# A change to a kernel

A Trainium2 kernel in raw Bass. Each change is traced through the code before it is run; then its result is given, and at the end why.

## The inputs

From the reference program:

~~~python
D_MODEL = 1024
BATCH = 1
SEQ = 512
DEPTH = 1
DEC_BATCH = 1
DEC_SEQ = 64
PAST_LEN = 256
EPS = 1e-6
F32 = jnp.float32
CHUNK = 64
N_PAST_CHUNKS = 8
BAND = (N_PAST_CHUNKS + 1) * CHUNK
WINDOW = N_PAST_CHUNKS * CHUNK
H_A = 8
DH_A = 64
WIDTH_A = H_A * DH_A
REL_CLIP = 128
H_B = 4
DK_B = 32
DV_B = 64
WIDTH_B = H_B * DV_B
GATE_RANK = 16
GATE_TAU = 16.0
H_C = 4
P_C = 64
WIDTH_C = H_C * P_C
N_GROUPS_C = 2
D_STATE = 64
CONV_W = 4
CONV_CH = WIDTH_C + 2 * N_GROUPS_C * D_STATE
D_MIX = WIDTH_A + WIDTH_B + WIDTH_C
IN_SPLIT = (WIDTH_A, WIDTH_A, WIDTH_A,
            H_B * DK_B, H_B * DK_B, WIDTH_B, GATE_RANK, WIDTH_B,
            WIDTH_C, CONV_CH, H_C)
IN_COLS = sum(IN_SPLIT)
N_EXPERT_GROUPS = 4
EXPERTS_PER_GROUP = 4
N_EXPERTS = N_EXPERT_GROUPS * EXPERTS_PER_GROUP
TOP_K_IN_GROUP = 2
D_EXPERT = 256
kernel_name = 'hybrid_streaming_encoder_step'
~~~

The reference program's inputs, by name, type and shape:

~~~text
x_prompt: float32 [1, 512, 1024]
x_sample: float32 [1, 64, 1024]
cache_k_a: float32 [1, 1, 256, 8, 64]
cache_v_a: float32 [1, 1, 256, 8, 64]
state_gla: float32 [1, 1, 4, 32, 64]
state_conv: float32 [1, 1, 3, 512]
state_ssm: float32 [1, 1, 4, 64, 64]
norm1_w: float32 [1, 1024]
w_in: float32 [1, 1024, 3092]
rel_bias_table: float32 [1, 8, 257]
gla_w_gate_up: float32 [1, 16, 128]
gla_b_gate: float32 [1, 128]
gla_norm_w: float32 [1, 64]
ssm_conv_w: float32 [1, 4, 512]
ssm_conv_b: float32 [1, 512]
ssm_dt_bias: float32 [1, 4]
ssm_a_log: float32 [1, 4]
ssm_d: float32 [1, 4]
ssm_norm_w: float32 [1, 256]
w_out: float32 [1, 1024, 1024]
norm2_w: float32 [1, 1024]
router_group_w: float32 [1, 1024, 4]
router_group_b: float32 [1, 4]
router_expert_w: float32 [1, 1024, 16]
router_expert_b: float32 [1, 16]
exp_w_gate: float32 [1, 16, 1024, 256]
exp_w_up: float32 [1, 16, 1024, 256]
exp_w_down: float32 [1, 16, 256, 1024]
final_norm_w: float32 [1024]
~~~

## The kernel

This version passes the check below. Parts that the changes do not touch are left out, as marked.

~~~python
from contextlib import ExitStack
import concourse.bass as bass
import numpy as np
from concourse import mybir
from concourse.alu_op_type import AluOpType as ALU
ACT = mybir.ActivationFunctionType
AX = mybir.AxisListType
F32 = mybir.dt.float32
I32 = mybir.dt.int32
U32 = mybir.dt.uint32
BF16 = mybir.dt.bfloat16
P = 128
def encoder_layer(nc, ins, outs):
    (x_prompt, x_sample, cache_k, cache_v, state_gla, state_conv, state_ssm, norm1_w, w_in, rel_table,
     gate_up, b_gate, gla_norm_w, conv_w, conv_b, dt_bias, a_log, d_skip, ssm_norm_w, w_out, norm2_w,
     rg_w, rg_b, re_w, re_b, exp_gate, exp_up, exp_down, final_w) = ins
    (y_prompt, y_sample, o_pk, o_pv, o_pg, o_pc, o_ps, o_sk, o_sv, o_sg, o_sc, o_ss) = outs
    D = x_prompt.shape[2]
    SEQ, DEC = x_prompt.shape[1], x_sample.shape[1]
    KD = D // P
    NT = SEQ // P + 1
    TOK = SEQ + DEC
    ROWS = [P] * (NT - 1) + [DEC]
    T0 = [P * i for i in range(NT)]
    HA, DH = cache_k.shape[3], cache_k.shape[4]
    WA = HA * DH
# ... lines 27 to 30 left out
    NE, _, FE = exp_gate.shape[1:]
    NG = rg_w.shape[2]
# ... lines 33 to 37 left out
    CAP = P
# ... lines 39 to 53 left out
    with ExitStack() as ctx:
        sems = {}
        def S(name):
            if name not in sems:
                sems[name] = ctx.enter_context(nc.semaphore(name))
            return sems[name]
        place = [0]
        def sb(name, shape, dt=F32, at=None):
            size = int(np.prod(shape[1:])) * mybir.dt.size(dt)
            size += (-size) % 32
            if at is None:
                at = place[0]
                place[0] += size
            return nc.alloc_sbuf_tensor_at(name, shape, dt, offset=base + at), at, at + size
# ... lines 68 to 70 left out
        wring, _, _ = sb("weight_ring", [P, NSLOT, KD * SLOT_W])
        down, down_at, down_end = sb("down_ring", [P, 2, FE // P * D])
        ident, _, _ = sb("ident", [P, P])
        triu, _, _ = sb("triu", [P, P])
        striu, _, _ = sb("striu", [P, P])
        ones, _, _ = sb("ones", [P, P])
        par, _, _ = sb("params_T", [P, 64])
        small, _, _ = sb("small", [P, 256])
        hT, hT_at, hT_end = sb("hT", [P, KD, TOK])
        mixT, mixT_at, e = sb("mixT", [P, KD, TOK])
        cso, _, e = sb("conv_state_out", [4, 2, CH], at=mixT_at)
        sto, _, e = sb("ssd_state_out", [PC, 2, 2 * P], at=e)
        assert e <= mixT_at + 4 * WA // P * TOK
        iot, _, e = sb("iota", [P, 2, P], I32, at=mixT_at + 4 * WA // P * TOK)
        lvf, _, e = sb("level_compare", [P, 3, P], at=e)
        prow, _, e = sb("params_rows", [64, P], at=e)
        gth, _, e = sb("gates_tanh", [P, 2, 512], at=e)
        assert e <= mixT_at + 4 * KD * TOK
        stage, stage_at, _ = sb("stage", [P, 2, D])
        mixer_at = place[0]
        kB, _, _ = sb("gla_kT", [P, TOK])
        qB, _, _ = sb("gla_qT", [P, TOK])
        bcum, _, _ = sb("gla_b", [P, TOK])
        wup, _, _ = sb("gla_w_up", [RANK, HB * DK])
        qbd, _, _ = sb("gla_q_blocks", [P, HB, P])
        qE, _, _ = sb("gla_q_decayed", [P, 2, HB, P])
        kE, _, _ = sb("gla_k_decayed", [P, 2, P])
        dif, _, _ = sb("gla_exponents", [P, 2, P])
        att, _, _ = sb("gla_scores", [P, HB, P])
        qs, _, _ = sb("gla_q_from_start", [P, P])
        kd, _, _ = sb("gla_k_to_end", [P, P])
        kdn, _, _ = sb("gla_k_to_end_nat", [P, P])
        Sg, _, _ = sb("gla_state", [P, 2, HB, DV])
        bv, _, _ = sb("gla_v", [P, NT, HB * DV])
        ogz, _, _ = sb("gates", [P, NT, HB * DV + HC * PC])
        lmask, _, _ = sb("level_masks", [P, 8, P], mybir.dt.uint8)
        gv, _, _ = sb("gla_o", [P, HB * DV])
        gt, _, _ = sb("gla_o_tmp", [P, HB * DV])
        xpre, _, e = sb("conv_in", [P, CH // P, TOK + 6], at=down_at)
# ... lines 110 to 115 stand in the diff
        xdt, _, _ = sb("ssd_x_dt", [P, HC, PC])
        xw, _, _ = sb("ssd_x_w", [P, HC, PC])
        xD, _, _ = sb("ssd_x_skip", [P, HC, PC])
        hst, _, _ = sb("ssd_state", [P, 2, 2, PC])
        yv, _, _ = sb("ssd_y", [P, HC * PC])
        yt, _, _ = sb("ssd_tmp", [P, HC * PC])
        xc, xc_at, xc_end = sb("conv_out", [P, CH // P, TOK + 4])
        ckT, _, e = sb("att_cached_kT", [P, WA // P, PAST], at=xc_at)
        cv, _, e = sb("att_cached_v", [P, PAST // P, WA], at=e)
        assert e <= xc_end
        qT, qT_at, _ = sb("att_qT", [P, WA // P, TOK])
        kT, kT_at, kT_end = sb("att_kT", [P, WA // P, TOK])
        V, _, _ = sb("att_v", [P, NT, WA])
        mixer_end = place[0]
        rtab, _, _ = sb("bias_table", [HA, 2 * CLIP + 1], at=qT_at)
        xrel, _, e = sb("bias_table_long", [HA, 384], at=qT_at + 1056)
        gtmp, _, e = sb("gla_tmp", [P, 2, TOK], at=kT_at)
        lrT, _, e = sb("gla_lowrank", [RANK, TOK], at=e)
        assert e <= kT_end
        bias, _, e = sb("att_bias", [P, HA, 2 * P], at=hT_at)
        Pm, _, e = sb("att_p", [P, 2, 512], at=e)
# ... lines 137 to 159 stand in the diff
        moe_end = e
        rw, _, _ = sb("router_w", [P, KD, NG + NE])
        rb, _, _ = sb("router_b", [P, NG + NE])
        desc, _, _ = sb("router_order", [P, 4])
        ebase, _, _ = sb("expert_base", [P, NE])
        ri, _, _ = sb("router_index", [P, 64], I32)
        slot_i, _, _ = sb("slot_iota_i", [P, CAP], I32)
        slot_f, _, _ = sb("slot_iota", [P, CAP])
        zmap, _, _ = sb("zero_map", [P, ROUNDS * SPAN // P], I32)
        dtw, _, _ = sb("dt_work", [P, 10, NT * HC])
        assert moe_end <= mixer_end, (moe_end, mixer_end)
        assert base + place[0] <= nc.sbuf_usable_end
        A_SSQ, A_MS, A_RS, A_MH = 0, 8, 16, 24
# ... lines 173 to 180 left out
        bank = [ctx.enter_context(nc.psum_tensor(f"bank{b}", [P, 512], F32)) for b in range(8)]
        relpos_d = nc.dram_tensor("relative_bias", [HA, 384], F32, kind="Internal").ap()
        h2_d = nc.dram_tensor("h2_rows", [TOK, D], F32, kind="Internal").ap()
        map_d = nc.dram_tensor("slot_tokens", [ROUNDS * SPAN, 1], I32, kind="Internal").ap()
        y_d = nc.dram_tensor("slot_outputs", [ROUNDS * SPAN, D], F32, kind="Internal").ap()
# ... lines 186 to 190 left out
        def tile_x(i, lo=0, hi=None):
            hi = D if hi is None else hi
            return x_prompt[0, T0[i]:T0[i] + P, lo:hi] if i < NT - 1 else x_sample[0, :, lo:hi]
        groups = [(C_BQ, 512), (C_LR, RANK + 512), (C_XBC, CH), (C_Q, WA), (C_K, WA), (C_V, WA)]
        G_B, G_LR, G_XBC, G_Q, G_K, G_V, G_WO0, G_WO1, G_EXP = range(9)
        def ring(g, width):
            return wring[:, g % NSLOT, 0:KD * width].rearrange("p (k c) -> p k c", k=KD)
        def w_done(g):
# ... lines 199 to 204 stand in the diff
        def seq(i):
            return i // (NT - 1)
        def nkeys(i):
            return T0[i] + P if i < NT - 1 else PAST + DEC
        def cols(i):
            c = T0[i] + (3 if i == NT - 1 else 0)
            return slice(c, c + ROWS[i])
        lev_key = [("lev", i, n) for i in range(NT) for n in range(len(levels(i)) - 1)]
        n_lev = [sum(len(levels(j)) for j in range(i)) for i in range(NT + 1)]
        def full(eng, key):
            b, n, _ = fills[key]
            eng.wait_ge(S(f"bank{b}_full"), n)
            return bank[b]
        def filled(eng, key):
            full(eng, key)
        def drained(eng, key):
            b, _, n = fills[key]
            eng.wait_ge(S(f"bank{b}_free"), n)
        def free(ins, key):
            ins.then_inc(S(f"bank{fills[key][0]}_free"), 1)
        @block.tensor
        def _(pe):
            mm, tr = nc.tensor.matmul, nc.tensor.transpose
            def fill(key, b):
                if count[b] > 0:
                    pe.wait_ge(S(f"bank{b}_free"), count[b])
                count[b] += 1
                full_count[b] += 1
                fills[key] = (b, full_count[b], count[b])
                return bank[b]
            def done(ins, key):
                ins.then_inc(S(f"bank{fills[key][0]}_full"), 1)
# ... lines 237 to 239 left out
            done(tr(o[:, 0:NPAR], prow[0:NPAR, :], ident[0:NPAR, 0:NPAR]), "par")
# ... lines 241 to 264 left out
            def landed(g):
                pe.wait_ge(S(f"w{g % NSLOT}_in"), w_done(g))
# ... lines 267 to 447 left out
            pe.wait_ge(S("conv_out"), 4)
            pe.wait_ge(S("zeroed"), 1)
# ... lines 450 to 475 left out
            def scores(n):
                i, h = divmod(n, HA)
                r, j, p0 = ROWS[i], h // 2, (h % 2) * DH
                if n == (NT - 1) * HA:
                    pe.wait_ge(S("cached_v_in"), 16)
                q = qT[p0:p0 + DH, j, T0[i]:T0[i] + r]
                o = fill(("S", n), 4 + h % 2)
                if i < NT - 1:
                    last = mm(o[0:r, 0:nkeys(i)], q, kT[p0:p0 + DH, j, 0:nkeys(i)], start=True, stop=True)
                else:
                    mm(o[0:r, 0:PAST], q, ckT[p0:p0 + DH, j, :], start=True, stop=True)
                    last = mm(o[0:r, PAST:PAST + DEC], q, kT[p0:p0 + DH, j, SEQ:TOK], start=True, stop=True)
                done(last, ("S", n))
            def weigh(n):
                i, h = divmod(n, HA)
# ... lines 491 to 495 left out
                for c, w_ in blocks:
                    last = tr(o[0:w_, (c // P) * r:(c // P) * r + r], Pm[0:r, n % 2, c:c + w_], ident[0:r, 0:r])
                done(last, ("PT", n))
            def values(n):
                i, h = divmod(n, HA)
# ... lines 501 to 507 left out
                for c, w_ in blocks:
                    b = c // P
                    if i < NT - 1:
                        v = V[0:w_, b, h * DH:(h + 1) * DH]
                    else:
                        v = cv[0:w_, b, h * DH:(h + 1) * DH] if c < PAST else V[0:w_, NT - 1, h * DH:(h + 1) * DH]
                    last = mm(bank[i % 2][0:r, h * DH:(h + 1) * DH], PT[0:w_, n % 2, b * r:(b + 1) * r], v,
                              start=(b == 0), stop=(b == len(blocks) - 1))
                last.then_inc(S("pv"), 1)
# ... lines 517 to 572 stand in the diff
                r = ROWS[i]
                for j in range(i):
                    mm(o[0:r, i * NE:(i + 1) * NE], ones_b[:, 0:r], picked[:, j, :], start=(j == 0), stop=False)
                last = mm(o[0:r, i * NE:(i + 1) * NE], before_b[0:r, 0:r], picked[0:r, i, :], start=(i == 0), stop=True)
            done(last, "pos")
            o = fill("tot", 2)
            for i in range(NT):
                r = ROWS[i]
                last = mm(o[:, 0:NE], ones_b[0:r, :], picked[0:r, i, :], start=(i == 0), stop=(i == NT - 1))
            done(last, "tot")
            def expert_ids(e):
# ... lines 584 to 587 left out
                for i in range(NT):
                    r = ROWS[i]
                    last = mm(o[:, 0:2], onehot[0:r, e % 2, i, :], tokid[0:r, i, :], start=(i == 0), stop=(i == NT - 1))
                done(last, ("ids", e))
            def expert_in(e):
                pe.wait_ge(S(f"xg{e % 2}_in"), 16 * (e // 2 + 1))
                for hf in range(2):
                    o = fill(("xgT", e, hf), hf)
                    for k in range(4):
                        last = tr(o[:, k * CAP:(k + 1) * CAP], xg[:, e % 2, (4 * hf + k) * P:(4 * hf + k + 1) * P], ident[:, :])
                    done(last, ("xgT", e, hf))
            def expert_up(e):
                g = G_EXP + e
                pe.wait_ge(S(f"w{g % NSLOT}_in"), w_done(g))
                drained(pe, ("xgT", e, 0))
                drained(pe, ("xgT", e, 1))
                w = wring[:, g % NSLOT, 0:2 * KD * FE].rearrange("p (u k f) -> p k u f", u=2, k=KD)
                o = fill(("gu", e), 2 + e % 2)
                for k in range(KD):
                    last = mm(o[:, :], xgT[:, e % 2, k, :], w[:, k], start=(k == 0), stop=(k == KD - 1))
# ... lines 608 to 614 left out
            def expert_down(e):
                drained(pe, ("hT", e))
                pe.wait_ge(S(f"down{e % 2}_in"), 16 * (e // 2 + 1))
# ... lines 618 to 667 left out
        def _(sp):
            def load(dst, src, sem):
                sp.dma_start(dst, src).then_inc(S(sem), 16)
# ... lines 671 to 684 left out
            for i in range(2, NT):
                filled(sp, ("xT", i - 2, 1))
                load(stage[0:ROWS[i], i % 2, :], tile_x(i), f"x{i % 2}_in")
            load(rtab[:, :], rel_table[0], "table_in")
            bc = lambda a, r: a.broadcast_to([P, r])
            load(small[:, A_AL:A_AL + HC], bc(a_log, HC), "ssd_params_in")
            load(small[:, A_DTB:A_DTB + HC], bc(dt_bias, HC), "ssd_params_in")
            load(small[:, A_D:A_D + HC], bc(d_skip, HC), "ssd_params_in")
            load(wup[:, :], gate_up[0], "wup_in")
            for h in range(HC):
                at = (2 * (h % 2) + h // 2) * NS
                load(yt[0:PC, at:at + NS], state_ssm[0, 0, h], "state_in")
            for g in (1, 2):
                c, w = groups[g]
                load(ring(g, w), w_in[0, :, c:c + w].rearrange("(k p) c -> p k c", p=P), f"w{g}_in")
            sp.wait_ge(S("zeroed"), 1)
            for h in range(HB):
                load(Sg[h * DK:(h + 1) * DK, 1, h, :], state_gla[0, 0, h], "gla_state_in")
            load(map_d.rearrange("(p c) one -> p (c one)", p=P), zmap[:, :], "map_zero")
            load(rw[:, :, 0:NG], rg_w[0].rearrange("(k p) c -> p k c", p=P), "router_w_in")
            load(rw[:, :, NG:NG + NE], re_w[0].rearrange("(k p) c -> p k c", p=P), "router_w_in")
            load(rb[:, 0:NG], bc(rg_b, NG), "router_b_in")
            load(rb[:, NG:NG + NE], bc(re_b, NE), "router_b_in")
            filled(sp, ("xT", NT - 1, 1))
            load(stage[:, :, 0:WA], cache_k[0, 0].rearrange("(c p) h d -> p c (h d)", p=P), "cached_k_in")
            last_use = {G_B: ("bv", NT - 1), G_LR: ("ogz", NT - 1), G_XBC: ("xbc", 3, 1), G_Q: ("q", 7), G_K: ("k", 7),
                        G_V: ("v", NT - 1), G_WO0: ("wo", NT - 1, 0), G_WO1: ("wo", NT - 1, 1)}
            for g in (G_Q, G_K, G_V, G_WO0, G_WO1):
                filled(sp, last_use[g - NSLOT])
                src = (w_in[0, :, groups[g][0]:groups[g][0] + WA] if g <= G_V
                       else w_out[0, :, (g - G_WO0) * 512:(g - G_WO0 + 1) * 512])
                load(ring(g, 512), src.rearrange("(k p) c -> p k c", p=P), f"w{g % NSLOT}_in")
            sp.wait_ge(S("bias_in"), 16)
            sp.wait_ge(S("cached_v_in"), 16)
            drained(sp, ("goT", NT - 1))
            drained(sp, ("syT", NT - 1))
            drained(sp, ("stT", 1))
            sp.wait_ge(S("states_out"), 16 * (2 * HB + 4 + 2))
            for i in range(NT):
# ... lines 724 to 741 stand in the diff
            with sp.If(fullest > CAP):
                with sp.Fori(0, MORE) as t:
                    dst = wring[:, 0, 0:2 * KD * FE].rearrange("p (u k f) -> p u k f", u=2, k=KD)
                    e = t % NE
                    for u, w in ((0, exp_gate), (1, exp_up)):
                        sp.dma_start(dst[:, u], w[0, bass.ds(e, 1)].rearrange("o (k p) f -> p (o k) f", p=P)
                                     ).then_inc(S("more_w"), 16)
                    sp.dma_start(down[:, 0, :].rearrange("p (j d) -> p j d", j=FE // P),
                                 exp_down[0, bass.ds(e, 1)].rearrange("o (j p) d -> p (o j) d", p=P)
                                 ).then_inc(S("more_w"), 16)
                    sp.wait_ge(S("more_y"), t + 1)
                    sp.sem_inc(S("more_y_seen"), 1)
            sp.nop()
        @block.gpsimd
        def _(pool):
            chain = [0]
            def link(ins):
                chain[0] += 1
                ins.then_inc(S("pool_chain"), 1)
                pool.wait_ge(S("pool_chain"), chain[0])
            g = nc.gpsimd
            link(g.memset(ones[:, :], 1.0))
            link(g.affine_select(out=triu[:, :], in_=ones[:, :], pattern=[[1, P]], compare_op=ALU.is_ge, fill=0.0,
                                 base=0, channel_multiplier=-1))
            link(g.affine_select(out=striu[:, :], in_=ones[:, :], pattern=[[1, P]], compare_op=ALU.is_gt, fill=0.0,
                                 base=0, channel_multiplier=-1))
            g.tensor_tensor(ident[:, :], triu[:, :], striu[:, :], ALU.subtract).then_inc(S("consts"), 1)
# ... lines 769 to 782 left out
            g.iota(ri[:, 40:44], pattern=[[-1, 4]], base=4, channel_multiplier=0).then_inc(S("zeroed"), 1)
            pool.wait_ge(S("zeroed"), 1)
            def inv_rms(col, out, n, rows, need, count, sem):
# ... lines 786 to 831 left out
            for e in range(NE):
# ... lines 833 to 835 left out
                g.indirect_dma_start(out=xg[:, e % 2, :], out_offset=None, in_=h2_d,
                                     in_offset=bass.IndirectOffsetOnAxis(ap=ri[:, 16 + e:17 + e].bitcast(U32), axis=0)
                                     ).then_inc(S(f"xg{e % 2}_in"), 16)
            def combine(slots):
                for i in range(NT):
# ... lines 841 to 843 left out
                    for k, dst in ((0, xg[0:r, i % 2, :]), (1, xgT[0:r, i % 2, :, :].rearrange("p k c -> p (k c)"))):
                        index = ri[0:r, k * NT + i:k * NT + i + 1].bitcast(U32)
                        g.indirect_dma_start(out=dst, out_offset=None, in_=slots,
                                             in_offset=bass.IndirectOffsetOnAxis(ap=index, axis=0)
                                             ).then_inc(S(f"yg{i % 2}_in"), 16)
# ... lines 849 to 856 left out
            with pool.If(fullest > CAP):
                pool.wait_ge(S("slots"), 1)
                pool.wait_ge(S("map_zero"), 16)
                for k in range(2):
                    for i in range(NT):
                        r = ROWS[i]
                        index = ri[0:r, k * NT + i:k * NT + i + 1].bitcast(U32)
                        g.indirect_dma_start(out=map_d, out_offset=bass.IndirectOffsetOnAxis(ap=index, axis=0),
                                             in_=ri[0:r, 32 + i:33 + i], in_offset=None).then_inc(S("map_written"), 16)
                pool.wait_ge(S("map_written"), 16 * 2 * NT)
                with pool.Fori(0, MORE) as t:
                    g.dma_start(ri[:, 61:62], map_d[bass.ds(t * CAP + SPAN, CAP), :]).then_inc(S("more_ids"), 16)
# ... lines 869 to 880 left out
        def _(act):
            a = nc.scalar.activation
            own = [0]
            def link(ins):
                own[0] += 1
                ins.then_inc(S("act_chain"), 1)
                act.wait_ge(S("act_chain"), own[0])
            def store(dst, src, sem):
                act.dma_start(dst, src).then_inc(S(sem), 16)
            def squares(i, rows, src, dump, sem):
                if i:
                    act.wait_ge(S(sem), i)
                a(dump, src, ACT.Square, accum_out=small[0:rows, A_SSQ + i:A_SSQ + i + 1]).then_inc(S(sem), 1)
            full(act, "par")
            free(a(par[:, 0:NPAR], bank[4][:, 0:NPAR], ACT.Copy), "par")
            for i in range(NT):
                r = ROWS[i]
                act.wait_ge(S(f"x{i % 2}_in"), 16 * (i // 2 + 1))
# ... lines 899 to 906 left out
            act.wait_ge(S("zeroed"), 1)
# ... lines 908 to 934 left out
            a(xpre[:, :, SEQ + 3:SEQ + 6], par[:, GCS:GCS + 12].rearrange("p (t j) -> p j t", j=4),
              ACT.Copy).then_inc(S("conv_state_placed"), 1)
            moved = [0]
            def move(key):
# ... lines 939 to 952 left out
                else:
                    dst = o_pk[0, 0, at] if n < NT - 1 else o_sk[0, 0]
                    src, sem = stage[0:r, n % 2, WA:2 * WA], f"k_out{n % 2}"
# ... lines 956 to 959 left out
                store(dst.rearrange("t h d -> t (h d)"), src, sem)
# ... lines 961 to 968 left out
            def tanh(j):
                act.wait_ge(S("conv_sum"), j + 1)
                if j:
                    act.wait_ge(S("conv_out"), j)
# ... lines 973 to 987 left out
            for i in range(NT):
# ... lines 989 to 1009 left out
                free(a(xnat[0:r, :], bank[2][0:r, 0:3 * P], ACT.Copy), ("xn", i))
# ... lines 1011 to 1018 left out
                free(a(kdn[0:r, :], bank[1][0:r, 0:P], ACT.Copy), ("kdT", i))
                full_mix(("go", i))
                free(a(gv[0:r, :], bank[7][0:r, 0:HB * DV], ACT.Copy), ("go", i))
                for key, b, c, kt in ((("goT", i), 7, (GGN, GGN), WA // P), (("syT", i), 2, (GSN, GSN + 1), WA // P + 2)):
                    full_mix(key)
                    a(mixT[:, kt, t0:t1], bank[b][:, 0:r], ACT.Copy, scale=par[:, c[0]:c[0] + 1])
                    free(a(mixT[:, kt + 1, t0:t1], bank[b][:, r:2 * r], ACT.Copy, scale=par[:, c[1]:c[1] + 1]), key)
                if i >= NT - 2:
                    s = seq(i)
                    drained(act, ("gkv", i))
                    for h in range(HB):
                        store((o_pg, o_sg)[s][0, 0, h], Sg[h * DK:(h + 1) * DK, s, h, :], "states_out")
            for s in range(2):
                full_mix(("stT", s))
                free(a(sto[:, s, :], bank[2][0:PC, 0:2 * P], ACT.Copy), ("stT", s))
                drained(act, ("stT", s))
                o = (o_ps, o_ss)[s][0, 0].rearrange("(g j) p n -> j p g n", j=2)
                for j in range(2):
                    store(o[j], sto[:, s, j * P:(j + 1) * P].rearrange("p (g n) -> p g n", g=2), "states_out")
            filled(act, ("stT", 1))
            act.dma_start(cv[:, :, :], cache_v[0, 0].rearrange("(c p) h d -> p c (h d)", p=P)).then_inc(S("cached_v_in"), 16)
            for c in range(PAST // P):
# ... lines 1041 to 1048 stand in the diff
                    act.wait_ge(S("negmax"), n + 1)
                    if n >= 2:
                        filled(act, ("PT", n - 2))
# ... lines 1052 to 1058 stand in the diff
                    full(act, ("PT", m))
                    if m >= 2:
                        act.wait_ge(S("pv"), m - 1)
                    src, nb, rest = bank[6 + m % 2], nk // P, nk % P
# ... lines 1063 to 1078 stand in the diff
            a(rt[:, R_V, :, 0:1], rt[:, R_V, :, 0:1], ACT.Exp).then_inc(S("router_exp"), 1)
            for e in range(-1, NE + 1):
                if 0 <= e < NE:
                    full(act, ("gu", e))
                    if e >= 2:
                        drained(act, ("gu", e - 2))
                    a(sg[:, e % 2, :], bank[2 + e % 2][:, 0:FE], ACT.Silu).then_inc(S("silu"), 1)
                if e >= 1:
                    d = e - 1
                    full(act, ("hT", d))
                    free(a(hidT[:, d % 2, :, :],
                           bank[4 + d % 2][:, 0:FE // P * CAP].rearrange("p (j c) -> p j c", j=FE // P), ACT.Copy),
                         ("hT", d))
                if e + 1 < NE:
                    full(act, ("xgT", e + 1, 0))
                    free(a(xgT[:, (e + 1) % 2, 0:4, :], bank[0][:, :].rearrange("p (k c) -> p k c", k=4), ACT.Copy),
                         ("xgT", e + 1, 0))
                if e >= 1:
                    if d >= 2:
                        act.wait_ge(S(f"y_out{d % 2}"), 16 * (d // 2))
                    full(act, ("ye", d, 0))
                    free(a(ye[:, d % 2, 0:512], bank[6][:, :], ACT.Copy), ("ye", d, 0))
                    drained(act, ("ye", d, 0))
                    drained(act, ("ye", d, 1))
                    store(y_d[d * CAP:(d + 1) * CAP, :], ye[:, d % 2, :], f"y_out{d % 2}")
            act.wait_ge(S("max_count"), 1)
            fullest = act.value_load(ri[0:1, 60:61], min_val=0, max_val=TOK)
            act.wait_ge(S("y_out0"), 16 * (NE // 2))
            act.wait_ge(S("y_out1"), 16 * (NE // 2))
            with act.If(fullest > CAP):
                with act.Fori(0, MORE) as t:
                    act.wait_ge(S("more_turned"), t + 1)
                    a(xgT[:, 0, 0:4, :], bank[0][:, :].rearrange("p (k c) -> p k c", k=4), ACT.Copy)
                    a(xgT[:, 0, 4:8, :], bank[1][:, :].rearrange("p (k c) -> p k c", k=4), ACT.Copy).then_inc(S("more_xT"), 1)
                    act.wait_ge(S("more_up"), t + 1)
                    a(sg[:, 0, :], bank[2][:, 0:FE], ACT.Silu).then_inc(S("more_silu"), 1)
                    act.wait_ge(S("more_hidden_turned"), t + 1)
                    a(hidT[:, 0, :, :], bank[4][:, 0:FE // P * CAP].rearrange("p (j c) -> p j c", j=FE // P),
                      ACT.Copy).then_inc(S("more_hiddenT"), 1)
                    act.wait_ge(S("more_down"), t + 1)
                    a(ye[:, 0, 0:512], bank[6][:, :], ACT.Copy)
                    a(ye[:, 0, 512:1024], bank[7][:, :], ACT.Copy).then_inc(S("more_y"), 1)
# ... lines 1121 to 1142 left out
        def _(dve):
            v = nc.vector
            chain = [0]
            def link(ins):
                chain[0] += 1
                ins.then_inc(S("dve_chain"), 1)
                dve.wait_ge(S("dve_chain"), chain[0])
            def col(c, n=1, rows=P):
                return small[0:rows, c:c + n]
            def mean(ssq, ms, n, rows, over, sem):
                v.tensor_scalar(col(ms, n, rows), col(ssq, n, rows), 1.0 / over, EPS, ALU.mult, ALU.add).then_inc(S(sem), 1)
# ... lines 1154 to 1197 left out
            v.tensor_scalar(dtw[:, 3, :], dtw[:, 2, :], 1.0, None, ALU.add).then_inc(S("dt_w"), 1)
# ... lines 1199 to 1209 left out
            v.tensor_tensor(col(A_A, NT * HC).rearrange("p (i h) -> p i h", i=NT),
                            col(A_DT, NT * HC).rearrange("p (i h) -> p i h", i=NT),
                            col(A_NA, HC).unsqueeze(1).broadcast_to([P, NT, HC]), ALU.mult).then_inc(S("a_ready"), 1)
            for i in range(NT):
                r = ROWS[i]
                dve.wait_ge(S("gates_tanh"), i + 1)
                v.scalar_tensor_tensor(out=ogz[0:r, i, :], in0=gth[0:r, i % 2, :], scalar=1.0, in1=ogz[0:r, i, :],
                                       op0=ALU.add, op1=ALU.mult).then_inc(S("gates"), 1)
# ... lines 1218 to 1224 left out
            for i in range(NT):
                r = ROWS[i]
                v.tensor_tensor_scan(bcum[:, T0[i]:T0[i] + r], ones[:, 0:r], gtmp[:, 0, T0[i]:T0[i] + r], 0.0,
                                     ALU.mult, ALU.add).then_inc(S("gla_b"), 1)
# ... lines 1229 to 1231 left out
            def conv_silu(j):
                dve.wait_ge(S("conv_tanh"), j + 1)
                v.scalar_tensor_tensor(out=xc[:, j, 0:L], in0=thx[:, 0:L], scalar=1.0, in1=ctmp[:, j % 2, 0:L],
                                       op0=ALU.add, op1=ALU.mult).then_inc(S("conv_out"), 1)
            for j in range(4):
# ... lines 1237 to 1241 left out
                if j >= 2:
                    dve.wait_ge(S("conv_out"), j - 1)
# ... lines 1244 to 1257 left out
            for i in range(NT):
# ... lines 1259 to 1315 left out
                v.tensor_tensor(col(A_W, HC, r), col(A_W, HC, r), col(A_DT + i * HC, HC, r), ALU.mult).then_inc(S("ssd_w"), 1)
# ... lines 1317 to 1338 left out
                v.tensor_tensor(yt[0:r, :], yt[0:r, :], xD[0:r, :, :].rearrange("p h c -> p (h c)"),
                                ALU.add).then_inc(S("ssd_sum"), 1)
# ... lines 1341 to 1347 left out
                mean(A_YS, A_YS, 2, r, HC * PC // 2, "ssd_mean")
                drained(dve, ("go", i))
                link(v.tensor_tensor(gt[0:r, :], gv[0:r, :], gv[0:r, :], ALU.mult))
                link(v.tensor_reduce(col(A_GS, HB, r), gt[0:r, :].rearrange("p (h c) -> p h c", h=HB), AX.X, ALU.add))
                mean(A_GS, A_GS, HB, r, DV, "gla_mean")
                o = full(dve, ("gkv", i))
                for h in range(HB):
                    p0, p1 = h * DK, (h + 1) * DK
                    ins = v.scalar_tensor_tensor(out=Sg[p0:p1, seq(i), h, :], in0=Sg[p0:p1, seq(i), h, :],
                                                 scalar=small[p0:p1, A_EBL:A_EBL + 1], in1=o[p0:p1, h * DV:(h + 1) * DV],
                                                 op0=ALU.mult, op1=ALU.add)
                free(ins, ("gkv", i))
                dve.wait_ge(S("gla_rms"), i + 1)
                link(v.tensor_tensor(gv[0:r, :].rearrange("p (h c) -> p h c", h=HB),
                                     gv[0:r, :].rearrange("p (h c) -> p h c", h=HB),
                                     col(A_GR, HB, r).unsqueeze(2).broadcast_to([r, HB, DV]), ALU.mult))
                v.tensor_tensor(gv[0:r, :], gv[0:r, :], ogz[0:r, i, 0:HB * DV], ALU.mult).then_inc(S("gla_gated"), 1)
                dve.wait_ge(S("ssd_rms"), i + 1)
                v.tensor_tensor(yv[0:r, :].rearrange("p (g c) -> p g c", g=2),
                                yv[0:r, :].rearrange("p (g c) -> p g c", g=2),
                                col(A_YR, 2, r).unsqueeze(2).broadcast_to([r, 2, HC * PC // 2]),
# ... lines 1369 to 1371 left out
            def att_norm(i):
                r = ROWS[i]
                if i == 0:
                    dve.wait_ge(S("states_out"), 16 * (2 + 2 * HB + 4))
                dve.wait_ge(S("pv"), HA * (i + 1))
                c = A_SUM + (i % 2) * HA
                link(v.reciprocal(col(A_RSUM + (i % 2) * HA, HA, r), col(c, HA, r)))
                o = bank[i % 2]
                free(v.tensor_tensor(attn[0:r, i % 2, :].rearrange("p (h d) -> p h d", h=HA),
                                     o[0:r, :].rearrange("p (h d) -> p h d", h=HA),
                                     col(A_RSUM + (i % 2) * HA, HA, r).unsqueeze(2).broadcast_to([r, HA, DH]), ALU.mult),
                     ("ao", i))
            def att_out(i):
                r = ROWS[i]
# ... lines 1386 to 1393 stand in the diff
                    if i == NT - 1:
                        link(v.tensor_tensor(o[0:r, P:nk], o[0:r, P:nk], bias[0:r, h, 2 * P - 1:P // 2 - 1:-1], ALU.add))
                    else:
# ... lines 1397 to 1438 stand in the diff
            def over(x, n):
                return x.broadcast_to([P, NT, n])
            def first_max(x, m, one_hot):
                link(v.tensor_reduce(m, x, AX.X, ALU.max))
                link(v.tensor_tensor(R(R_EQ), x, over(m, 4), ALU.is_equal))
                link(v.tensor_tensor(R(R_EQ), R(R_EQ), desc[:, :].unsqueeze(1).broadcast_to([P, NT, 4]), ALU.mult))
                link(v.tensor_reduce(rt[:, R_X, :, 0:1], R(R_EQ), AX.X, ALU.max))
                link(v.tensor_tensor(one_hot, R(R_EQ), over(rt[:, R_X, :, 0:1], 4), ALU.is_equal))
            G = lgt[:, :, 0:NG]
# ... lines 1448 to 1451 left out
            link(v.tensor_tensor(rt[:, R_TMP, :, :].rearrange("p i (g j) -> p i g j", g=NG),
                                 lgt[:, :, NG:].rearrange("p i (g j) -> p i g j", g=NG),
                                 R(R_OHG).unsqueeze(3).broadcast_to([P, NT, NG, EG]), ALU.mult))
            for i in range(NT):
                ins = v.tensor_reduce(rt[:, R_SEL, i, 0:4], rt[:, R_TMP, i, :].rearrange("p (g j) -> p j g", g=NG), AX.X, ALU.add)
            link(ins)
            first_max(R(R_SEL), VM1, R(R_K1))
            link(v.scalar_tensor_tensor(out=R(R_L2), in0=R(R_K1), scalar=NEG, in1=R(R_SEL), op0=ALU.mult, op1=ALU.add))
# ... lines 1460 to 1462 left out
            for k, a_ in ((R_K1, R_A1), (R_K2, R_A2)):
                for i in range(NT):
                    ins = v.tensor_tensor(rt[:, a_, i, :].rearrange("p (g j) -> p g j", g=NG),
                                          rt[:, R_OHG, i, 0:4].unsqueeze(2).broadcast_to([P, NG, EG]),
                                          rt[:, k, i, 0:4].unsqueeze(1).broadcast_to([P, NG, EG]), ALU.mult)
            link(ins)
            v.tensor_tensor(picked[:, :, :], R(R_A1, NE), R(R_A2, NE), ALU.add).then_inc(S("picks"), 1)
            dve.wait_ge(S("picks"), 1)
            o = full(dve, "pos")
# ... lines 1472 to 1478 left out
            def mark_slots(e):
# ... lines 1480 to 1483 left out
                v.tensor_tensor(onehot[:, e % 2, :, :], slot_f[:, :].unsqueeze(1).broadcast_to([P, NT, CAP]),
                                place_e[:, :, e:e + 1].broadcast_to([P, NT, CAP]), ALU.is_equal).then_inc(S("slot_one_hot"), 1)
# ... lines 1486 to 1520 left out
            v.tensor_copy(ri[:, 60:61], col(A_MAX)).then_inc(S("max_count"), 1)
# ... lines 1522 to 1543 left out
            with dve.If(fullest > CAP):
                with dve.Fori(0, MORE) as t:
                    dve.wait_ge(S("more_silu"), t + 1)
                    v.tensor_tensor(hid[:, 0, :], bank[2][:, FE:2 * FE], sg[:, 0, :], ALU.mult).then_inc(S("more_hidden"), 1)
# ... lines 1548 to 1557 left out
            for i in range(NT):
                r = ROWS[i]
                dve.wait_ge(S(f"yg{i % 2}_in"), 32 * (i // 2 + 1))
                link(v.scalar_tensor_tensor(out=x1[0:r, i, :], in0=xg[0:r, i % 2, :], scalar=rt[0:r, R_V, i, 2:3],
                                            in1=x1[0:r, i, :], op0=ALU.mult, op1=ALU.add))
                v.scalar_tensor_tensor(out=x1[0:r, i, :], in0=xgT[0:r, i % 2, :, :].rearrange("p k c -> p (k c)"),
                                       scalar=rt[0:r, R_V, i, 3:4], in1=x1[0:r, i, :], op0=ALU.mult,
                                       op1=ALU.add).then_inc(S("combined"), 1)
# ... lines 1566 to 1585 left out
    db, dec, _ = sh['x_sample']
    depth, _, _, ha, dh = sh['cache_k_a']
# ... lines 1588 to 1597 left out
~~~

## The check

Each version is built for the chip and then run in the instruction-level simulator with its race detector on. The run must end, and the outputs must be finite and agree with the reference within bounds. A version can fail by a data race, a semaphore race, a deadlock, NaN or inf, wrong values, a read of memory that it has not written, or a refusal by the build. The simulator fills memory that was never written with NaN and refuses most reads of bytes that still belong to an earlier tile.

## Change 1, to the kernel above

~~~diff
--- before.py
+++ after.py
@@ -110,6 +110,8 @@
         ctmp, _, e = sb("conv_sum", [P, 2, TOK + 4], at=e + (-e) % 32)
         thx, _, e = sb("conv_tanh", [P, TOK + 4], at=e + (-e) % 32)
         assert e <= down_end
+        h2T, _, e = sb("h2T", [P, 2, KD, P], at=down_at + 4 * (FE // P) * D)
+        assert e <= down_end
         xnat, _, _ = sb("xB_nat", [P, 3 * P])
         dec, _, _ = sb("ssd_decay", [P, HC, P])
         cbm, _, _ = sb("ssd_cb", [P, 2, P])
@@ -137,23 +139,25 @@
         PT, _, e = sb("att_pT", [P, 2, 512], at=e)
         assert e <= hT_end
         x1, _, e = sb("x1", [P, NT, D], at=mixer_at)
-        attn, _, _ = sb("att_out", [P, 2, WA], at=e)
         h2, _, e = sb("h2", [P, 2, D], at=e)
         w2b, _, e = sb("norm2_b", [P, D], at=e)
         wfb, _, e = sb("final_b", [P, D], at=e)
+        attn, _, e2 = sb("att_out", [P, 2, WA], at=e)
+        dump, _, e2 = sb("norm2_squares", [P, D], at=e2)
+        xg, _, e = sb("expert_x", [P, 2, D], at=e)
+        assert e2 <= e
+        lgt, _, e = sb("router_logits", [P, NT, NG + NE], at=e)
+        ones_b, _, e = sb("ones_bf16", [P, P], BF16, at=e)
+        before_b, _, e = sb("earlier_bf16", [P, P], BF16, at=e)
+        tokid, _, e = sb("token_parts", [P, NT, 2], BF16, at=e)
         assert e <= xc_at, (e, xc_at)
-        xg, _, e = sb("expert_x", [P, 2, D], at=e)
         xgT, _, e = sb("expert_xT", [P, 2, KD, CAP], at=e)
         sg, _, e = sb("expert_silu", [P, 2, FE], at=e)
         hid, _, e = sb("expert_hidden", [P, 2, FE], at=e)
         hidT, _, e = sb("expert_hiddenT", [P, 2, FE // P, CAP], at=e)
         ye, _, e = sb("expert_y", [P, 2, D], at=e)
         rt, _, e = sb("router", [P, 20, NT, NE], at=e)
-        lgt, _, e = sb("router_logits", [P, NT, NG + NE], at=e)
         picked, _, e = sb("picked", [P, NT, NE], BF16, at=e)
-        ones_b, _, e = sb("ones_bf16", [P, P], BF16, at=e)
-        before_b, _, e = sb("earlier_bf16", [P, P], BF16, at=e)
-        tokid, _, e = sb("token_parts", [P, NT, 2], BF16, at=e)
         place_e, _, e = sb("place_or_none", [P, NT, NE], at=e)
         idp, _, e = sb("token_tile_start", [P, 2, 1], at=e)
         onehot, _, e = sb("slot_one_hot", [P, 2, NT, CAP], BF16, at=e)
@@ -199,6 +203,13 @@
             return sum(32 if k == G_B or k >= G_EXP else 16 for k in range(g % NSLOT, g + 1, NSLOT))
         HALF = TOK // 2
         HALVES = [slice(0, HALF), slice(HALF, TOK)]
+        NA = NT * HA
+        LAST_STEP = 17
+        WO_PARTS = {2: 3, 3: 3, 4: 2, 6: 3, 7: 3, 8: 2}
+        WO_ADD = {5: 0, 9: 1}
+        def steps_behind(n):
+            return [(i, n - 10 - HA * i) for i in reversed(range(NT)) if 0 <= n - 10 - HA * i <= LAST_STEP]
+        HEADS = NA + 3 + LAST_STEP
         LEV = [64, 32, 16, 8, 4, 2, 1]
         def levels(i):
             return [m for m in LEV if 2 * m <= ROWS[i]] + [0]
@@ -517,56 +528,60 @@
             def att_mixT(i):
                 r = ROWS[i]
                 drained(pe, ("ao", i))
-                o = fill(("aoT", i), 2 + i % 2)
+                o = fill(("aoT", i), 2)
                 for j in range(4):
                     last = tr(o[:, j * r:(j + 1) * r], attn[0:r, i % 2, j * P:(j + 1) * P], ident[0:r, 0:r])
                 done(last, ("aoT", i))
-            NA = NT * HA
-            for n in range(NA + 3):
+            landed(G_WO0)
+            landed(G_WO1)
+            drained(pe, ("goT", NT - 1))
+            drained(pe, ("syT", NT - 1))
+            wo_k = {}
+            def out_proj(i, parts):
+                for _ in range(parts):
+                    hf, k = divmod(wo_k.get(i, 0), KD)
+                    if k == 0:
+                        fill(("wo", i, hf), 3)
+                        if hf == 0:
+                            drained(pe, ("aoT", i))
+                    last = mm(bank[3][0:ROWS[i], 0:512], mixT[:, k, T0[i]:T0[i] + ROWS[i]], ring(G_WO0 + hf, 512)[:, k, :],
+                              start=(k == 0), stop=(k == KD - 1))
+                    if k == KD - 1:
+                        done(last, ("wo", i, hf))
+                    wo_k[i] = wo_k.get(i, 0) + 1
+            def turn_h2(i, hf):
+                r = ROWS[i]
+                pe.wait_ge(S("h2"), i + 1)
+                o = fill(("h2T", i, hf), 2)
+                for k in range(4):
+                    last = tr(o[:, k * r:k * r + r], h2[0:r, i % 2, (4 * hf + k) * P:(4 * hf + k + 1) * P], ident[0:r, 0:r])
+                done(last, ("h2T", i, hf))
+            def logits(i):
+                r = ROWS[i]
+                drained(pe, ("h2T", i, 0))
+                drained(pe, ("h2T", i, 1))
+                if i == 0:
+                    pe.wait_ge(S("router_w_in"), 32)
+                o = fill(("lg", i), 2)
+                for k in range(KD):
+                    last = mm(o[0:r, 0:NG + NE], h2T[:, i % 2, k, 0:r], rw[:, k, :], start=(k == 0), stop=(k == KD - 1))
+                done(last, ("lg", i))
+            for n in range(HEADS):
                 if n < NA:
                     scores(n)
                 if 1 <= n <= NA:
                     weigh(n - 1)
                 if 2 <= n <= NA + 1:
                     values(n - 2)
-                if n >= 10 and (n - 10) % HA == 0 and (n - 10) // HA < NT - 1:
-                    att_mixT((n - 10) // HA)
-            att_mixT(NT - 1)
-            landed(G_WO0)
-            landed(G_WO1)
-            def out_proj(i):
-                if i == 0:
-                    drained(pe, ("goT", NT - 1))
-                    drained(pe, ("syT", NT - 1))
-                drained(pe, ("aoT", i))
-                for hf in range(2):
-                    w = ring(G_WO0 + hf, 512)
-                    fill(("wo", i, hf), hf)
-                    for k in range(KD):
-                        last = mm(bank[hf][0:ROWS[i], 0:512], mixT[:, k, T0[i]:T0[i] + ROWS[i]], w[:, k, :],
-                                  start=(k == 0), stop=(k == KD - 1))
-                    done(last, ("wo", i, hf))
-            def router(i):
-                r = ROWS[i]
-                pe.wait_ge(S("h2"), i + 1)
-                for hf in range(2):
-                    o = fill(("h2T", i, hf), 2 + hf)
-                    for k in range(4):
-                        last = tr(o[:, k * r:k * r + r], h2[0:r, i % 2, (4 * hf + k) * P:(4 * hf + k + 1) * P], ident[0:r, 0:r])
-                    done(last, ("h2T", i, hf))
-                drained(pe, ("h2T", i, 0))
-                drained(pe, ("h2T", i, 1))
-                if i == 0:
-                    pe.wait_ge(S("router_w_in"), 32)
-                o = fill(("lg", i), 4)
-                for k in range(KD):
-                    last = mm(o[0:r, 0:NG + NE], hT[:, k, T0[i]:T0[i] + r], rw[:, k, :], start=(k == 0), stop=(k == KD - 1))
-                done(last, ("lg", i))
-            for i in range(NT + 1):
-                if i < NT:
-                    out_proj(i)
-                if i >= 1:
-                    router(i - 1)
+                for i, step in steps_behind(n):
+                    if step == 0:
+                        att_mixT(i)
+                    if step in WO_PARTS:
+                        out_proj(i, WO_PARTS[step])
+                    if step in (12, 14):
+                        turn_h2(i, (step - 12) // 2)
+                    if step == 16:
+                        logits(i)
             pe.wait_ge(S("picks"), 1)
             o = fill("pos", 5)
             for i in range(NT):
@@ -724,18 +739,24 @@
                 load(x1[0:ROWS[i], i, :], tile_x(i), "x1_in_residual")
             load(w2b[:, :], bc(norm2_w, D), "norm_rows_in")
             load(wfb[:, :], final_w.rearrange("(o d) -> o d", o=1).broadcast_to([P, D]), "norm_rows_in")
+            def load_down(e):
+                load(down[:, e % 2, :].rearrange("p (j d) -> p j d", j=FE // P),
+                     exp_down[0, e].rearrange("(j p) d -> p j d", p=P), f"down{e % 2}_in")
             for e in range(NE):
                 g = G_EXP + e
                 filled(sp, last_use[g - NSLOT] if g - NSLOT in last_use else ("gu", e - NSLOT))
                 dst = wring[:, g % NSLOT, 0:2 * KD * FE].rearrange("p (u k f) -> p u k f", u=2, k=KD)
                 load(dst[:, 0], exp_gate[0, e].rearrange("(k p) f -> p k f", p=P), f"w{g % NSLOT}_in")
                 load(dst[:, 1], exp_up[0, e].rearrange("(k p) f -> p k f", p=P), f"w{g % NSLOT}_in")
+                if e == 0:
+                    sp.wait_ge(S("conv_out"), 4)
+                    load_down(0)
                 if e >= 2:
+                    if e == 2:
+                        filled(sp, ("lg", NT - 1))
+                        load_down(1)
                     filled(sp, ("ye", e - 2, 1))
-                else:
-                    sp.wait_ge(S("conv_out"), 4)
-                load(down[:, e % 2, :].rearrange("p (j d) -> p j d", j=FE // P),
-                     exp_down[0, e].rearrange("(j p) d -> p j d", p=P), f"down{e % 2}_in")
+                    load_down(e)
             sp.wait_ge(S("max_count"), 1)
             fullest = sp.value_load(ri[0:1, 60:61], min_val=0, max_val=TOK)
             drained(sp, ("ye", NE - 1, 1))
@@ -1041,8 +1062,7 @@
                 full_mix(("ckT", c))
                 free(a(ckT[:, :, c * P:(c + 1) * P], bank[(0, 6)[c]][:, :].rearrange("p (j t) -> p j t", j=4), ACT.Copy),
                      ("ckT", c))
-            NA = NT * HA
-            for n in range(NA + 1):
+            for n in range(HEADS):
                 if n < NA:
                     i, h = divmod(n, HA)
                     r, nk = ROWS[i], nkeys(i)
@@ -1052,7 +1072,7 @@
                     c = A_SUM + (i % 2) * HA + h
                     free(a(Pm[0:r, n % 2, 0:nk], bank[4 + h % 2][0:r, 0:nk], ACT.Exp,
                            bias=small[0:r, A_NM + n % 4:A_NM + n % 4 + 1], accum_out=small[0:r, c:c + 1]), ("S", n))
-                if n >= 1:
+                if 1 <= n <= NA:
                     m = n - 1
                     i, h = divmod(m, HA)
                     r, nk = ROWS[i], nkeys(i)
@@ -1063,16 +1083,21 @@
                     if rest:
                         a(PT[0:rest, m % 2, nb * r:(nb + 1) * r], src[0:rest, nb * r:(nb + 1) * r], ACT.Copy)
                     free(a(PT[:, m % 2, 0:nb * r], src[:, 0:nb * r], ACT.Copy), ("PT", m))
-            for i in range(NT):
-                r = ROWS[i]
-                drained(act, ("wo", i, 0))
-                drained(act, ("wo", i, 1))
-                squares(i, r, x1[0:r, i, :], xgT[0:r, 1, :, :].rearrange("p k c -> p (k c)"), "norm2_sq")
-                act.wait_ge(S("h2"), i + 1)
-                store(h2_d[T0[i]:T0[i] + r, :], h2[0:r, i % 2, :], f"h2_out{i % 2}")
-                full(act, ("h2T", i, 0))
-                free(a(hT[:, 0:4, T0[i]:T0[i] + r], bank[2][:, 0:4 * r].rearrange("p (k t) -> p k t", k=4), ACT.Copy),
-                     ("h2T", i, 0))
+                for i, step in steps_behind(n):
+                    r = ROWS[i]
+                    if step == 10:
+                        drained(act, ("wo", i, 0))
+                        drained(act, ("wo", i, 1))
+                        squares(i, r, x1[0:r, i, :], dump[0:r, :], "norm2_sq")
+                    if step == 12:
+                        act.wait_ge(S("h2"), i + 1)
+                        store(h2_d[T0[i]:T0[i] + r, :], h2[0:r, i % 2, :], f"h2_out{i % 2}")
+                    if step == 13:
+                        full(act, ("h2T", i, 0))
+                        if i >= 2:
+                            filled(act, ("lg", i - 2))
+                        free(a(h2T[:, i % 2, 0:4, 0:r], bank[2][:, 0:4 * r].rearrange("p (k t) -> p k t", k=4), ACT.Copy),
+                             ("h2T", i, 0))
             act.wait_ge(S("router_sub"), 1)
             a(rt[:, R_SUB, :, 0:4], rt[:, R_SUB, :, 0:4], ACT.Exp).then_inc(S("router_exp"), 1)
             act.wait_ge(S("router_sub"), 2)
@@ -1386,8 +1411,36 @@
                 o = full(dve, ("aoT", i))
                 free(v.tensor_copy(mixT[:, 0:4, T0[i]:T0[i] + r], o[:, 0:4 * r].rearrange("p (k t) -> p k t", k=4)),
                      ("aoT", i))
-            for n in range(NT * HA + 3):
-                if n < NT * HA:
+            dve.wait_ge(S("zeroed"), 1)
+            v.tensor_copy(ones_b[:, :], ones[:, :])
+            v.tensor_copy(before_b[:, :], striu[:, :])
+            v.tensor_copy(slot_f[:, :], slot_i[:, :])
+            v.tensor_copy(tokid[:, :, 0], ri[:, 32:33].broadcast_to([P, NT]))
+            for i in range(NT):
+                v.memset(tokid[:, i, 1:2], float(i))
+            v.tensor_copy(desc[:, :], ri[:, 40:44])
+            v.tensor_copy(ebase[:, :], ri[:, 48:48 + NE])
+            link(v.memset(lgt[:, :, :], 0.0))
+            def residual(i, hf):
+                if i == 0 and hf == 0:
+                    dve.wait_ge(S("x1_in_residual"), 16 * NT)
+                    dve.wait_ge(S("norm_rows_in"), 32)
+                    dve.wait_ge(S("router_b_in"), 32)
+                r = ROWS[i]
+                o = full(dve, ("wo", i, hf))
+                x = x1[0:r, i, hf * 512:(hf + 1) * 512]
+                free(v.tensor_tensor(x, x, o[0:r, :], ALU.add), ("wo", i, hf))
+            def norm2(i):
+                r = ROWS[i]
+                dve.wait_ge(S("norm2_sq"), i + 1)
+                mean(A_SSQ + i, A_MS + i, 1, r, D, "norm2_mean")
+                dve.wait_ge(S("norm2_rms"), i + 1)
+                if i >= 2:
+                    dve.wait_ge(S(f"h2_out{i % 2}"), 16 * (i // 2))
+                v.scalar_tensor_tensor(out=h2[0:r, i % 2, :], in0=x1[0:r, i, :], scalar=col(A_RS + i, 1, r),
+                                       in1=w2b[0:r, :], op0=ALU.mult, op1=ALU.mult).then_inc(S("h2"), 1)
+            for n in range(HEADS):
+                if n < NA:
                     i, h = divmod(n, HA)
                     r, nk = ROWS[i], nkeys(i)
                     o = full(dve, ("S", n))
@@ -1397,42 +1450,22 @@
                         w = min(nk, 2 * P)
                         link(v.tensor_tensor(o[0:r, nk - w:nk], o[0:r, nk - w:nk], bias[:, h, w - 1::-1], ALU.add))
                     v.tensor_reduce(col(A_NM + n % 4, 1, r), o[0:r, 0:nk], AX.X, ALU.max, negate=True).then_inc(S("negmax"), 1)
-                if n >= 10 and (n - 10) % HA == 0 and (n - 10) // HA < NT - 1:
-                    att_norm((n - 10) // HA)
-                    att_out((n - 10) // HA)
-            att_norm(NT - 1)
-            att_out(NT - 1)
-            dve.wait_ge(S("x1_in_residual"), 16 * NT)
-            dve.wait_ge(S("norm_rows_in"), 32)
-            dve.wait_ge(S("router_b_in"), 32)
-            dve.wait_ge(S("zeroed"), 1)
-            v.tensor_copy(ones_b[:, :], ones[:, :])
-            v.tensor_copy(before_b[:, :], striu[:, :])
-            v.tensor_copy(slot_f[:, :], slot_i[:, :])
-            v.tensor_copy(tokid[:, :, 0], ri[:, 32:33].broadcast_to([P, NT]))
-            for i in range(NT):
-                v.memset(tokid[:, i, 1:2], float(i))
-            v.tensor_copy(desc[:, :], ri[:, 40:44])
-            v.tensor_copy(ebase[:, :], ri[:, 48:48 + NE])
-            link(v.memset(lgt[:, :, :], 0.0))
-            for i in range(NT):
-                r = ROWS[i]
-                for hf in range(2):
-                    o = full(dve, ("wo", i, hf))
-                    x = x1[0:r, i, hf * 512:(hf + 1) * 512]
-                    free(v.tensor_tensor(x, x, o[0:r, :], ALU.add), ("wo", i, hf))
-                dve.wait_ge(S("norm2_sq"), i + 1)
-                mean(A_SSQ + i, A_MS + i, 1, r, D, "norm2_mean")
-                dve.wait_ge(S("norm2_rms"), i + 1)
-                if i >= 2:
-                    dve.wait_ge(S(f"h2_out{i % 2}"), 16 * (i // 2))
-                v.scalar_tensor_tensor(out=h2[0:r, i % 2, :], in0=x1[0:r, i, :], scalar=col(A_RS + i, 1, r),
-                                       in1=w2b[0:r, :], op0=ALU.mult, op1=ALU.mult).then_inc(S("h2"), 1)
-                o = full(dve, ("h2T", i, 1))
-                free(v.tensor_copy(hT[:, 4:8, T0[i]:T0[i] + r], o[:, 0:4 * r].rearrange("p (k t) -> p k t", k=4)),
-                     ("h2T", i, 1))
-                o = full(dve, ("lg", i))
-                free(v.tensor_tensor(lgt[0:r, i, :], o[0:r, 0:NG + NE], rb[0:r, :], ALU.add), ("lg", i))
+                for i, step in steps_behind(n):
+                    r = ROWS[i]
+                    if step == 0:
+                        att_norm(i)
+                        att_out(i)
+                    if step in WO_ADD:
+                        residual(i, WO_ADD[step])
+                    if step == 11:
+                        norm2(i)
+                    if step == 15:
+                        o = full(dve, ("h2T", i, 1))
+                        free(v.tensor_copy(h2T[:, i % 2, 4:8, 0:r], o[:, 0:4 * r].rearrange("p (k t) -> p k t", k=4)),
+                             ("h2T", i, 1))
+                    if step == 17:
+                        o = full(dve, ("lg", i))
+                        free(v.tensor_tensor(lgt[0:r, i, :], o[0:r, 0:NG + NE], rb[0:r, :], ALU.add), ("lg", i))
             drained(dve, ("lg", NT - 1))
             def R(k, n=4):
                 return rt[:, k, :, 0:n]
~~~

### Trace

1. The diff, hunk by hunk.
- Hunk 1: new `h2T` [P,2,KD,P] in `down` slot 1.
- Hunk 2: `attn` and new `dump` now share bytes with `xg`; `xg`, `lgt`, `ones_b`, `before_b`, `tokid` move below `xc_at`.
- Hunk 3: `NA`, `LAST_STEP`, `steps_behind`, `HEADS`.
- Hunk 4 (PE): `aoT`, `h2T`, `lg` go to bank 2, `wo` to bank 3, all inside the head loop; `landed(G_WO0/1)` and the `goT`/`syT` drains move ahead of it.
- Hunk 5 (SP): `load_down(1)` moves to e == 2, behind `("lg", NT-1)`.
- Hunks 6, 7 (ACT): squares, `h2` store and `h2T` copy go into the head loop.
- Hunks 8, 9 (DVE): the constants block moves ahead of the head loop; residual, norm2, `h2T` and `lg` steps go inside it.

2. Numbers. NT = 5, NA = 40, HEADS = 60. Tile i runs step s at n = 10+8i+s. Tile 4, step 17 is n = 59, the last trip, so every step runs. `WO_PARTS` sums to 16 = 2·KD: half 0 ends at step 4 and is added at 5, half 1 ends at 8 and is added at 9.

3. `h2T` size. `down` is 2·2·1024·4 = 16384 bytes. `h2T` starts at +8192 and is 2·8·128·4 = 8192 bytes, so `e == down_end` and the assert holds. `xpre`, `ctmp`, `thx` share these bytes; PE passes `conv_out >= 4` before attention, and each `h2T` write follows a PE fill.

4. Does `assert e <= xc_at` hold? Offsets from `mixer_at`: `kB`,`qB`,`bcum` 0–6912; `wup` –7424; `qbd` –9472; `qE` –13568; `kE`,`dif` –15616; `att` –17664; `qs`,`kd`,`kdn` –19200; `Sg` –21248; `bv` –26368; `ogz` –36608; `lmask` –37632; `gv` –38656; `gt` –39680; `xnat` –41216; `dec` –43264; `cbm` –44288. One line (113–115 range) may remain unprinted. `xdt`,`xw`,`xD` add 3072, `hst`,`yv`,`yt` add 3072, so `xc_at` is at least 50432. New side: `x1` 0–20480, `h2` –28672, `w2b` –32768, `wfb` –36864, `xg` –45056, `lgt` –45456, padded 45472, `ones_b` –45728, `before_b` –45984, `tokid` –46016. 46016 ≤ 50432. `attn` 36864–40960 and `dump` 40960–45056 fit `xg` exactly. `moe_end` grows by nothing.

5. What lies under the moved constants? Bytes 45056–46016 fall after `cbm`, on `xdt`/`xw` if no buffer is hidden there, otherwise on an SSD buffer between `cbm` and `xdt`. DVE now writes `ones_b`, `before_b`, `tokid`, `lgt` ahead of its head loop, and the block's own wait is `dve.wait_ge(S("zeroed"), 1)`, long since met. The old place had `x1_in_residual` ahead of it, which carried all of SP's drains. Could a PE read of `xdt`/`xw` for tile 4 be unordered? In the tile-4 trip DVE passes `drained(dve, ("go", i))`, `full(dve, ("gkv", i))` and `ssd_rms >= 5`, and several `link` waits. `ssd_rms` follows the sum of `yt`, which needs the SSD output matmuls. The state-update matmul and its DVE reader lie in lines left out, so their order against these copies cannot be read. No printed line shows a late access.

6. The other targets of the block. `slot_f`, `desc`, `ebase` have their own bytes; their sources are covered by `zeroed`. The closing `link` ends the block before any reader. `lgt` is zeroed before step 17 writes rows 0:r.

7. `attn` on `lmask`, `gv`, `gt`, `xnat`. First write is `att_norm(0)`, behind `states_out >= 224` and `pv >= 8`. PE's `values` come after the hoisted `drained(pe, ("goT", 4))` and `syT`, which cover the last `gv` readers. `dump` on `xnat`/`dec`/`cbm` is written later still, behind `wo` drains. Successive `dump` writes are chained by `norm2_sq >= i` in `squares`.

8. Hoisted PE waits: deadlock? `G_WO1` loads after `("v", NT-1)` fills, before attention. ACT frees `goT`, `syT` in its mixer loop, before its head loop. Neither needs attention work.

9. `x1_in_residual`, now awaited by DVE at n = 15. SP needs `bias_in`, `cached_v_in`, `goT`, `syT`, `stT`, `states_out`; the printed producers all precede ACT's head loop. The loads come before SP's expert loop, so the wait is met.

10. Bank 2 order. `steps_behind` lists the higher tile first. PE order: aoT0 (n=10), aoT1 (18), h2T0.0 (22), h2T0.1 (24), then at n = 26 aoT2 and lg0, h2T1.0 (30), h2T1.1 (32), aoT3 and lg1 (34). Frees: aoT0 DVE 10, aoT1 DVE 18, ACT 23, DVE 25, aoT2 DVE 26, lg0 DVE 27, ACT 31. Same order. Each fill waits for `free == count`, so increments of `bank2_free` and `bank2_full` alternate strictly; each wait has one possible satisfier. End: aoT4 and lg2 (42), h2T3 (46, 48), lg3 (50), h2T4 (54, 56), lg4 (58), freed at 59.

11. Cycle at n = 26? PE aoT2 needs `("ao",2)` from DVE trip 26, which needs `pv >= 24`, given by `values(23)` at PE trip 25. lg0 needs aoT2 freed in the same DVE trip, available once aoT2 fills. At n = 22 PE runs wo of tile 1, then `turn_h2(0,0)` needing `h2 >= 1` from DVE trip 21, which needs ACT's squares at trip 20, which needs `("wo",0,1)` freed at DVE trip 19, filled at PE trip 18. ACT trip 20 needs `PT 19`, PE trip 20, which needs only earlier trips. Every wait points backward or earlier in the same trip.

12. Bank 3. wo0.0 (12–14), freed 15; wo0.1 (16–18), freed 19; wo1.0 fills at 20. Interleaved matmuls use other banks, so no `start=True` clears the open group's bits; the Trainium skill, "PSUM — Partial Sum Buffer", confines the clear to the output's bank.

13. `h2` slot reuse. `norm2(2)` at trip 37 overwrites slot 0. It waits `h2_out0 >= 16` for the store. PE's reads `turn_h2(0,·)` are closed by DVE's own `full(("h2T",0,1))` at trip 25, matmuls completing in order.

14. `h2T` slot reuse. ACT has `filled(act, ("lg", i-2))`. DVE passed `full(("lg",0))` at trip 27 before writing slot 0 at trip 41. `logits(i)` drains both halves and reads only 0:r. `hT`, holding `bias`/`Pm`/`PT`, is no longer written here.

15. `small` columns `A_SSQ+i`, `A_MS+i`, `A_RS+i` are per tile; `mixT[:, 0:4]` per tile is ordered by `drained(pe, ("aoT", i))`.

16. SP. `load_down(1)` over `h2T` waits for lg4, the last reader. `down1_in` still counts experts 1, 3, … to 16·(e//2+1). At e = 2 the weight wait concerns a slot freed by a `wo` fill or `gu` of an earlier expert, not needing `down1`; `expert_down(1)` then finds its load issued before `("ye",0,1)` is awaited. `load_down(0)` touches only slot 0.

17. `xg` gathers over `attn`/`dump` follow the router, after `picks`, hence after every attention and squares access; the gather's wait lines are left out.

18. Weighing. No printed line gives a certain fault. The riskiest new access is the early constants block of step 5 over SSD buffers, covered as far as printed by DVE's `ssd_rms` and `gkv` waits; next is `load_down(1)`, closed by `filled(sp, ("lg", NT - 1))`. The version is expected to pass, with a data race as the residual risk.

Verdict before the run: it passes the check (chance of passing: 66 in 100).

### Result

The version passed the check.

## Why change 1 passed

A near version deadlocked:

~~~text
DeadlockException: Deadlock detected!
simulate(): machine quiescent with 33 timeline(s) still parked — deadlock:
  core 0 I-1426: parked on SemWait { wait: SyncWait { sync_type: semaphore, id: 106, ant_name: Some("bank2_free"), wait_mode: sem_ge_imm, wait_value: Some(31), wait_reg: None }, receive_overhead_ns: 29 }
  core 0 I-2600: parked on SemWait { wait: SyncWait { sync_type: semaphore, id: 105, ant_name: Some("bank3_full"), wait_mode: sem_ge_imm, wait_value: Some(34), wait_reg: None }, receive_overhead_ns: 0 }
[cut]
~~~

From that version to this one:

~~~diff
--- before.py
+++ after.py
@@ -209,5 +209,5 @@
         WO_ADD = {5: 0, 9: 1}
         def steps_behind(n):
-            return [(i, n - 10 - HA * i) for i in range(NT) if 0 <= n - 10 - HA * i <= LAST_STEP]
+            return [(i, n - 10 - HA * i) for i in reversed(range(NT)) if 0 <= n - 10 - HA * i <= LAST_STEP]
         HEADS = NA + 3 + LAST_STEP
         LEV = [64, 32, 16, 8, 4, 2, 1]
~~~

The tightest place is PSUM bank 2, which now serves `aoT`, `h2T` and `lg`. Tiles start 8 trips apart, so at n = 26 tile 2 is at step 0 (`att_mixT`) and tile 0 is at step 16 (`logits`). The same pairing recurs at 34 and 42.

The rule comes from the code: `fill` waits `bank{b}_free >= count[b]`, so a fill needs the previous fill of that bank freed. DVE frees `("aoT", 2)` in trip 26 but frees `("lg", 0)` only at `step == 17`, trip 27. `reversed(range(NT))` makes PE fill `aoT` first, which matches DVE's order.

With plain `range(NT)`, PE fills `("lg", 0)` first and then waits on `bank2_free` to fill `("aoT", 2)`. DVE sits in `att_out(2)` at `full(dve, ("aoT", i))` and never reaches trip 27. I-1426, parked on `bank2_free`, is likely that PE wait. I-2600, parked on `bank3_full`, is likely SP waiting downstream on `filled(sp, last_use[...])` for `("wo", NT - 1, 0)`. The values 31 and 34 depend on fills in left-out lines, and DVE's entry is not among the printed ones. Neither version was run on a chip.

The trace in hindsight. Steps 10 and 11 decided it: higher tile first, `aoT2` before `lg0` at n = 26.

Step 1 miscounts the hunks: there are ten, 6 to 8 for ACT and 9 and 10 for DVE. It also lists `xg` as moving, but `xg` follows `wfb` in both versions, 36864 past `mixer_at`; only the assert now covers it.

Step 4, "One line (113–115 range) may remain unprinted", is false: all six lines stand in the diff, `xdt` follows `cbm`, and `xc_at` is exactly 50432 past `mixer_at`. Step 5's constants therefore lie on `xdt` and `xw`, and step 7's list for `dump` misses `xdt`, whose bytes 44288–45056 it also covers.

Step 8, "`G_WO1` loads after `("v", NT-1)` fills", is false: the printed loads imply NSLOT = 3, so `last_use[7 - 3]` is `("k", 7)`; the conclusion stands.

Steps 5, 9 and 17 rested on left-out lines; the race detector found nothing there. Step 18 ranked step 5 riskiest, while the near run failed on bank 2's order.

To carry over. When several pipeline stages are folded into one loop and share a PSUM bank guarded by full and free counts, find each trip where two fills of that bank coincide. Check that the first one filled is freed before its consumer engine waits on the second.
